# A change to a kernel

A Trainium2 kernel in raw Bass. Each change is traced through the code before it is run; then its result is given, and at the end why.

## The inputs

From the reference program:

~~~python
D_MODEL = 2048
BATCH = 1
SEQ = 512
DEPTH = 1
CHUNK = 64
D_MIX = D_MODEL
ATTN_WIDTH = D_MIX // 2
SSD_WIDTH = D_MIX - ATTN_WIDTH
ATTN_HEAD_DIM = 128
ATTN_Q_HEADS = ATTN_WIDTH // ATTN_HEAD_DIM
ATTN_KV_HEADS = 2
ROPE_THETA = 500000.0
ROPE_PARTIAL_DIV = 4
IDX_HEADS = 16
IDX_HEAD_DIM = 64
IDX_TOPK_MAX = 256
Q_BLOCK = 128
SSD_HEAD_DIM = 64
SSD_HEADS = SSD_WIDTH // SSD_HEAD_DIM
SSD_GROUPS = 4
SSD_HEADS_PER_GROUP = SSD_HEADS // SSD_GROUPS
SSD_STATE = 128
SSD_CONV = 4
SSD_CHUNK = CHUNK
SSD_XBC_WIDTH = SSD_WIDTH + 2 * SSD_GROUPS * SSD_STATE
DEEPNORM_ALPHA = (2.0 * DEPTH) ** 0.25
DEEPNORM_BETA = (8.0 * DEPTH) ** -0.25
LN_EPS = 1e-5
RMS_EPS = 1e-5
IN_WIDTHS = (
    ATTN_Q_HEADS * ATTN_HEAD_DIM,
    ATTN_KV_HEADS * ATTN_HEAD_DIM,
    ATTN_KV_HEADS * ATTN_HEAD_DIM,
    ATTN_WIDTH,
    IDX_HEADS * IDX_HEAD_DIM,
    IDX_HEAD_DIM,
    IDX_HEADS,
    SSD_WIDTH,
    SSD_XBC_WIDTH,
    SSD_HEADS,
)
IN_TOTAL = sum(IN_WIDTHS)
VALUE_COL = 2
def setup_inputs(seed=0):
    out = dict(first_inputs(seed))
    for name, value in second_inputs(seed + 1).items():
        if name != "x":
            out[name + "_2"] = value
    return out
def setup_inputs(seed=0):
    import zlib
    import numpy as np
    out = dict(_drawn_inputs(seed))
    spreads = {}
    factors = {'conv_b': 7.585,
     'ln_b': 3.834,
     'norm1_g_2': 5.291,
     'gm_norm_g_2': 8.0,
     'gm_bs_2': 4.269,
     'q_norm_g_2': 8.0,
     'k_norm_g_2': 8.0,
     'out_norm_g_2': 6.091,
     'norm2_g_2': 4.954,
     'b_group_2': 8.0,
     'b_route_2': 8.0}
    for name, (base, spread) in spreads.items():
        noise = np.random.default_rng([zlib.crc32(name.encode()), seed]).standard_normal(out[name].shape)
        drawn = base * np.exp(spread * noise) if base else spread * noise
        out[name] = __import__('jax').numpy.asarray(drawn.astype(out[name].dtype))
    for name, factor in factors.items():
        out[name] = (out[name] * factor).astype(out[name].dtype)
    return out
~~~

## The kernel

This version passes the check below. Parts that the changes do not touch are left out, as marked.

~~~python
import concourse.bass as bass
from concourse import mybir
from contextlib import ExitStack
import numpy as np
F32 = mybir.dt.float32
I32 = mybir.dt.int32
ALU = mybir.AluOpType
ACT = mybir.ActivationFunctionType
AX = mybir.AxisListType
P = 128
S = 512
D = 2048
TT = S // P
KD = D // P
# ... lines 15 to 31 left out
def host_constants():
# ... lines 33 to 64 left out
    at, cols, out = 0, {}, []
    for name, a in parts.items():
        a = np.ascontiguousarray(a).astype(np.float32)
        cols[name] = (at, at + a.shape[1])
        at += a.shape[1]
        out.append(a)
    return np.concatenate(out, 1), cols
# ... lines 72 to 75 left out
    def do(self, ins, sem=None, value=None):
        if sem is None:
            self.n += 1
            ins.then_inc(self.own, 1)
            self.last = (self.own, self.n)
        else:
            if value is None:
                value = self.counts[sem.name] = self.counts.get(sem.name, 0) + 1
            ins.then_inc(sem, 1)
            self.last = (sem, value)
    def settle(self):
        self.eng.wait_ge(*self.last)
def program(nc, a, out):
    ctx = ExitStack()
    with ctx:
# ... lines 91 to 93 left out
        def sem(name):
            if name not in sems:
                sems[name] = ctx.enter_context(nc.semaphore(name))
            return sems[name]
        RX = sb("RX", [P, 8192])
        RH = sb("RH", [P, 8192])
# ... lines 100 to 103 left out
        cst = sb("cst", [P, CONST.shape[1]])
        C = {k: cst[:, i:j] for k, (i, j) in COLS.items()}
        ident = C["ident"]
# ... lines 107 to 113 stand in the diff
        macc_halves = macc.rearrange("p (h c) -> p h c", h=2)
        mring = RG[:, 2048:6144].rearrange("p (s n) -> p s n", s=2)
        xs = RH[:, 0:4096].rearrange("p (t e) -> p t e", t=TT)
        bfm = RH[:, 4096:6144].rearrange("p (g t) -> p g t", g=SG)
        cfm = RH[:, 6144:8192].rearrange("p (g t) -> p g t", g=SG)
# ... lines 119 to 124 left out
        T_PARTS = {first: [RA[:, b:b + 512].rearrange("p (t e) -> p t e", t=2) for b in (1024, second)] for first, second in ((0, 4096), (1, 9600))}
# ... lines 126 to 134 left out
        qT = RH[:, 0:4096].rearrange("p (h t) -> p h t", h=QH)
        qiT = RH[:, 4096:8192].rearrange("p (h t) -> p h t", h=QH)
# ... lines 137 to 189 left out
        LTs = RA[:, 9728:10240]
# ... lines 191 to 287 left out
        w_in, w_out, w_in2, w_out2 = a["w_in"][0], a["w_out"][0], a["w_in_2"][0], a["w_out_2"][0]
# ... lines 289 to 298 left out
        first = {}
        for n, ch in enumerate(chunks):
            first.setdefault(ch[0], n)
        FAST_X, FAST_OUT = [1, 2, 3] + list(range(first["z"], first["za"])), [first["out"] + 1, first["out"] + 2]
        FAST = FAST_X + FAST_OUT
        Z_AT = first["z"]
        def quarters(c):
            kind, kk = chunks[c][0], chunks[c][4]
            return [(h, n) for h in range(kk // 8) for n in range(1 if kind == "small" else 2)]
        def releases(c):
            return [(1, 1), (0, 1), (0, 0), (1, 0)] if c in FAST else quarters(c)
        loads, load_of, release_of = [], {}, {}
        landed = [0, 0, 0, 0]
        slots_in_turn = [0, 1, 2, 3]
        for c, ch in enumerate(chunks):
            for q in quarters(c):
                s = slots_in_turn[len(loads)]
                landed[s] += 32 if ch[0] in ("small", "out2") else 16
                load_of[c, q] = (s, landed[s])
                loads.append((c, q))
            for q in releases(c):
                release_of[c, q] = len(slots_in_turn) - 3
                slots_in_turn.append(load_of[c, q][0])
        last_release = [max(release_of[x] for x in loads if load_of[x][0] == s) for s in range(4)]
        SEVEN = (("M1", "A11", (0, 0), 0), ("M5", "S1", (0, 1), 1), ("M2", "A12", (1, 0), 0), ("M3", "S4", (1, 1), 1),
                 ("M6", "S2", (0, 1), 2), ("M7", "S3", (0, 0), 3), ("M4", "A22", (1, 0), 0))
        def left(c, name):
            act, sums = (M, sums_out) if c in FAST_OUT else (X, sums_late if c >= Z_AT else sums_x)
# ... lines 327 to 331 left out
        def z_part(c, tokens, columns):
            at = 4 * (c - Z_AT) + 2 * columns
            return Zk[:, 2 * tokens:2 * tokens + 2, at:at + 2, :]
        def quarter(c, q):
            return W[:, load_of[c, q][0], :, :]
# ... lines 337 to 344 left out
        def posts(c):
            kind = chunks[c][0]
            i = c - first[kind]
            if kind == "xbc":
                return [("T", c, j) for j in range(4)] if i < 3 else []
            if kind in ("q", "qi", "q2", "k2"):
# ... lines 351 to 365 stand in the diff
        def at_step(t):
            return Z_AT + t // KD, t % KD
        CUM_AT, ROWS_AT, KI_AT = at_step(3), at_step(5), at_step(6)
        FRONT_AT = {at_step(SSD_FIRST + 2 * i): i for i in range(16)}
        BACK_AT = {at_step(SSD_FIRST + 2 + 2 * i): i for i in range(16)}
        GATED_AT = (first["qi"] + 1, 1)
        STAGES = [list(range(0, 18)), list(range(18, 27))]
        IX_AT = first["q"]
# ... lines 374 to 376 left out
        POST_AT = {(c + 1, 8 if c in FAST else 12): c for c in (first["qi"], first["q"], first["q"] + 1, first["q2"], first["k2"])}
        ZA_AT = first["za"]
# ... lines 379 to 390 left out
        SB_AT = first["va"]
        SCORES_AT, LOGA_AT, SUMS_AT, HEAD_AT, SPATIAL_AT = {1: 0, 7: 1, 13: 2, 19: 3}, {5: 0, 11: 1, 17: 2, 24: 3}, {7: 0, 13: 1, 19: 2, 26: 3}, {11: 0, 18: 1, 23: 2, 30: 3}, 31
        GATED2_AT = (first["out2"], 3)
        FOLD_AT = (first["out2"] + 1, 6)
        TURN_ROWS_AT = {(first["out2"] + 2, 2 + n): (2 * n, 2 * n + 1) for n in range(4)}
        LAST2 = first["out2"] + 3
        WS_TURN_AT = 9
        CHOOSE_AT = [(IX_AT + 1, kt) for kt in (3, 4, 7, 8, 9, 10, 11)] + [(IX_AT + 2, kt) for kt in (1, 2, 3, 7, 8, 9, 10, 11, 13)]
        for kt in range(KD):
# ... lines 400 to 503 left out
        def filled(eng, key):
            b, n = use[key]
            eng.wait_ge(bank_full[b], n + 1)
            return ps[b]
# ... lines 508 to 511 left out
        x_landed = sem("x_landed")
        slot_free = sem("slot_free")
        w_landed = [sem(f"w_landed{i}") for i in range(4)]
# ... lines 515 to 519 left out
        LAST_OUT, FIRST_IN = first["out"] + 3, first["q2"]
# ... lines 521 to 534 left out
        piece_landed = [sem(f"piece{s}") for s in range(14)] + w_landed
# ... lines 536 to 541 left out
        def _(sp):
# ... lines 543 to 555 left out
            by_k = lambda x, v: x[v * D:(v + 3) * D].rearrange("(v p k) -> p v k", v=3, k=KD)
            by_half = lambda x, v: x[v * D:(v + 1) * D].rearrange("(h q j) -> q h j", h=2, j=8)
# ... lines 558 to 561 left out
            SMALL.append((bmod[:, 5, :], a["b_mod_2"][5 * D:6 * D].rearrange("(p k) -> p k", k=KD)))
            SMALL.append((lmod[:, 5, :], a["mod_layer_2"][0, 5 * D:6 * D].rearrange("(p k) -> p k", k=KD)))
# ... lines 564 to 567 left out
            ident_cols = slice(*COLS["ident"])
            sp.dma_start(ident, a["const"][:, ident_cols]).then_inc(sem("ident_landed"), 16)
# ... lines 570 to 574 left out
            def expert_piece(n):
                pos, which = divmod(n, 6)
                e = pos if pos < KEPT else expert_at[0]
                sp.dma_start(pieces[n % PIECES], halves[which][e]).then_inc(piece_landed[n % PIECES], 16)
            n = 0
            for c, q in loads:
                kind, w, col, width, kk, _ = chunks[c]
                h, half = q
# ... lines 583 to 589 stand in the diff
                if kind == "small":
                    sp.dma_start(W[:, s, :, 0:80], rows[:, 8 * h:8 * h + 8, C_KI:C_KI + 80]).then_inc(w_landed[s], 16)
                    sp.dma_start(W[:, s, :, 80:96], rows[:, 8 * h:8 * h + 8, C_DT:C_DT + 16]).then_inc(w_landed[s], 16)
                elif kind == "out2":
                    for part in range(2):
                        at = 4 * (1 - part)
                        sp.dma_start(W[:, s, 4 * part:4 * part + 4, :], rows[:, at:at + 4, col + 256 * half:col + 256 * half + 256]).then_inc(w_landed[s], 16)
                else:
                    at = 8 * (1 - h) if kind == "out" else 8 * h
                    sp.dma_start(W[:, s, :, :], rows[:, at:at + 8, col + 256 * half:col + 256 * half + 256]).then_inc(w_landed[s], 16)
                n += 1
                if (c, q) == (first["out2"] + 1, (0, 1)):
                    filled(sp, ("P", first["ua"], 3))
                    for m in range(0, 4):
                        expert_piece(m)
                if (c, q) == (first["out2"] + 2, (0, 1)):
                    sp.wait_ge(sem("spatial_ready"), 1)
# ... lines 607 to 613 stand in the diff
                    for dst, src in SMALL[1:]:
                        sp.dma_start(dst, src).then_inc(small_landed, 16)
            sp.wait_ge(slot_free, max(last_release[0:2]))
            expert_piece(6)
            expert_piece(7)
            sp.wait_ge(slot_free, max(last_release[2:4]))
            expert_piece(8)
            expert_piece(9)
            sp.wait_ge(slot_free, len(loads))
            expert_piece(10)
            expert_piece(11)
            sp.wait_ge(sem("act_stored"), 48 + 16 * TT)
            expert_piece(12)
            expert_piece(13)
            sp.wait_ge(sem("out_stored"), 16 * TT)
            for n in range(14, 18):
                expert_piece(n)
            for n in range(PIECES, 6 * NE):
                pos, which = divmod(n - PIECES, 6)
                done = last_block[pos] + 1
                if which in (GATE0, UP0):
                    sp.wait_ge(sem("half_up"), done)
                if which in (GATE1, UP1):
                    sp.wait_ge(sem("up_done"), done)
                if which == DOWN0:
                    sp.wait_ge(sem("half_down"), done)
                if which == DOWN1:
                    sp.wait_ge(sem("down_done"), done)
                if n == 6 * KEPT:
                    sp.wait_ge(sem("order_known"), 1)
                if n >= 6 * KEPT and n % 6 == 0:
                    col = STREAM[n // 6]
                    expert_at[0] = sp.value_load(permi[col:col + 1, 0:1], min_val=0, max_val=NE - 1)
                expert_piece(n)
            sp.wait_ge(sem("over_known"), 1)
            over = sp.value_load(nbi[0:1, 0:1], min_val=0, max_val=NOVER - 1)
            with sp.Fori(0, NOVER // 4) as i:
                with sp.If(i * 4 < over):
                    for w in range(4):
                        u = w % 2
                        e = sp.value_load(blki[0:1, bass.ds(i * 4 + w, 1)], min_val=0, max_val=NE - 1)
                        at = OVER_PIECES[w]
                        sp.wait_ge(sem("half_up"), i * 4 + (NST + OVER_FREED[w]))
                        sp.dma_start(pieces[at[GATE0]], wgv[0][e]).then_inc(piece_landed[at[GATE0]], 16)
                        sp.dma_start(pieces[at[UP0]], wuv[0][e]).then_inc(piece_landed[at[UP0]], 16)
                        sp.wait_ge(sem("up_done"), i * 4 + (NST + OVER_FREED[w]))
                        sp.dma_start(pieces[at[GATE1]], wgv[1][e]).then_inc(piece_landed[at[GATE1]], 16)
                        sp.dma_start(pieces[at[UP1]], wuv[1][e]).then_inc(piece_landed[at[UP1]], 16)
                        sp.wait_ge(sem("down_done"), i * 4 + (NST + OVER_FREED[w]))
                        sp.dma_start(pieces[at[DOWN0]], wdv[0][e]).then_inc(piece_landed[at[DOWN0]], 16)
                        sp.dma_start(pieces[at[DOWN1]], wdv[1][e]).then_inc(piece_landed[at[DOWN1]], 16)
        @block.gpsimd
        def _(pool):
# ... lines 667 to 685 left out
            for s in range(6 * KD):
                v, kt = divmod(s, KD)
                if s == MODS_BEFORE_Z:
# ... lines 689 to 695 stand in the diff
            pool.wait_ge(mod_used, 6 * KD)
            pool.dma_start(gmg, bcast_row(a["gm_norm_g_2"][0])).then_inc(sem("late_landed"), 16)
            pool.dma_start(WS, a["gm_ws_2"][0].rearrange("g t q -> t g q")).then_inc(sem("late_landed"), 16)
            pool.wait_ge(sem("spatial_ready"), 1)
            for h in range(2):
                part = slice(1024 * h, 1024 * h + 1024)
                pool.dma_start(WR[:, 8 * h:8 * h + 8, 0:4], a["w_group_2"][0, part].rearrange("(q j) n -> q j n", j=8)).then_inc(sem("router_landed"), 16)
                pool.dma_start(WR[:, 8 * h:8 * h + 8, 4:36], a["w_route_2"][0, part].rearrange("(q j) n -> q j n", j=8)).then_inc(sem("router_landed"), 16)
# ... lines 704 to 750 left out
        def _(pe):
# ... lines 752 to 784 left out
            def logits(u):
                g, i, hh = HALVES[u]
                nk = (i + 1) * P
                if u == 0:
                    for j in range(KVH):
                        pe.wait_ge(*freed(("T", first["kv"], j)))
# ... lines 791 to 809 left out
            def scores(h):
                if h == 0:
                    for jj in range(4):
                        pe.wait_ge(*freed(("T", first["q2"], jj)))
                        pe.wait_ge(*freed(("T", first["k2"], jj)))
# ... lines 815 to 830 left out
            def values(h):
                pe.wait_ge(sem("a_ready"), h + 1)
                bk = claim(("O", h))
                for i in range(TT):
                    for j in range(i + 1):
                        ins = nc.tensor.matmul(bk[:, i * P:(i + 1) * P], tri(ATall, j)[:, (i - j) * P:(i - j + 1) * P], V2[:, j, h * P:(h + 1) * P],
                                               start=j == 0, stop=j == i)
                full(ins, ("O", h))
# ... lines 839 to 845 left out
            def beside(c, kt):
# ... lines 847 to 897 left out
                if (c, kt) == KV_AT:
                    pe.wait_ge(sem("rope_ready"), first["kv"] - first["qi"] + 1)
# ... lines 900 to 908 left out
            def project(c):
                kind, w, col, width, kk, token_major = chunks[c]
                act = {"out": M, "out2": yT}.get(kind, X)
                banks = []
                for kt in range(kk):
                    ka = (kt + 8) % KD if kind == "out" else kt
# ... lines 915 to 919 left out
                    if k == 0:
                        for q in quarters(c):
                            if q[0] == h:
                                s, count = load_of[c, q]
                                pe.wait_ge(w_landed[s], count)
                    if c == 0:
                        pe.wait_ge(*freed(("xT", kt)))
                    for j in range(4):
# ... lines 928 to 930 left out
                        if kind == "small":
                            ins = nc.tensor.matmul(banks[j][:, 0:width], act[:, ka, j * P:(j + 1) * P], quarter(c, (h, 0))[:, k, 0:width],
                                                   start=kt == 0, stop=kt == kk - 1)
                            if k == 7 and j == 3 and kt < kk - 1:
                                ins.then_inc(slot_free, 1)
                        elif token_major:
                            for n in range(2):
                                ins = nc.tensor.matmul(banks[j][:, 256 * n:256 * n + 256], act[:, ka, j * P:(j + 1) * P], quarter(c, (h, n))[:, k, :],
                                                       start=kt == 0 and n == 0, stop=kt == kk - 1, skip_group_check=True)
                                if k == 7 and j == 3 and (n == 0 or kt < kk - 1):
                                    ins.then_inc(slot_free, 1)
                        else:
                            ins = nc.tensor.matmul(banks[j][:, :], quarter(c, (h, j // 2))[:, k, (j % 2) * P:(j % 2 + 1) * P], act[:, kt, :],
                                                   start=kt == 0, stop=kt == kk - 1)
                            if k == 7 and j % 2 and kt < kk - 1:
                                ins.then_inc(slot_free, 1)
                        if kt == kk - 1:
                            full(ins, key)
                            if j == 3:
                                pe.wait_ge(*last[0])
                                pe.sem_inc(slot_free, 1 if token_major else 2)
# ... lines 952 to 954 left out
            def project_seven(c):
                token_major = chunks[c][5]
                kt = 0
                for n, (name, factor, q, _) in enumerate(SEVEN):
                    a = left(c, factor)
                    b = quarter(c, q)
# ... lines 961 to 963 left out
                    if name in ("M1", "M2", "M3"):
                        s, count = load_of[c, q]
                        pe.wait_ge(w_landed[s], count)
                    elif name in ("M5", "M6", "M7"):
                        pe.wait_ge(sem("right_sums"), 3 * FAST.index(c) + ("M5", "M6", "M7").index(name) + 1)
                    for k in range(8):
                        for j in range(2):
                            part, tile = slice(256 * j, 256 * j + 256), slice(j * P, j * P + P)
                            x, y = (a[:, k, tile], b[:, k, :]) if token_major else (b[:, k, tile], a[:, k, :])
                            ins = nc.tensor.matmul(bk[:, part], x, y, start=name not in ("M2", "M3") and k + j == 0, stop=k == 7, skip_group_check=True)
                            if k + j == 0 and name in ("M6", "M7", "M4"):
                                ins.then_inc(slot_free, 1)
                            if k == 7 and j == 1:
                                full(ins, ("P", c, name))
                                if name == "M4":
                                    pe.wait_ge(*last[0])
                                    pe.sem_inc(slot_free, 1)
# ... lines 981 to 983 left out
            def project_tiles(c, between):
                act = {"out": M, "out2": yT}.get(chunks[c][0], X)
                kk = chunks[c][4]
                for j in range(4):
                    bk = claim(("P", c, j))
# ... lines 989 to 1005 stand in the diff
                        pe.sem_inc(slot_free, 1)
                    if (c, j) in MODSUM_TILE:
                        mod_sum(MODSUM_TILE[c, j])
# ... lines 1009 to 1020 left out
            def route_first():
                bk = claim("LT")
                pe.wait_ge(sem("router_folded"), 1)
                for k in range(8):
                    pe.wait_ge(*freed(("hR", k)))
                    lo = 64 * (k % 2)
                    ins = nc.tensor.matmul(bk[lo:lo + 36, :], WR[:, k, :], XP[:, k, :], start=k < 2, stop=False, skip_group_check=True)
                ins.then_inc(sem("first_routed"), 1)
            def route_rows(tt):
                bk = ps[use["LT"][0]]
                for q in range(2):
                    pe.wait_ge(*freed(("hS", tt, q)))
                for j in range(8):
                    lo = 64 * (j % 2)
                    ins = nc.tensor.matmul(bk[lo:lo + 36, tt * P:(tt + 1) * P], WR[:, 8 + j, :], XS[tt % 2][:, j, :], start=False, stop=tt == 3 and j >= 6,
                                           skip_group_check=True)
                if tt < 3:
                    ins.then_inc(sem("rows_routed"), 1)
                else:
                    full(ins, "LT")
# ... lines 1041 to 1051 left out
            def post(c):
                kind = chunks[c][0]
                i = c - first[kind]
                for key in posts(c):
# ... lines 1056 to 1063 left out
                    else:
                        pe.wait_ge(sem("rope_ready"), c - first["qi"] + 1)
                        transposes(key, [T[:, tt, j * P:(j + 1) * P] for tt in range(TT)])
            def index_scores(part):
                pe.wait_ge(sem("index_turned"), 1)
                for m in part:
                    hd, i = IX[m]
                    bk = claim(("IX", i, hd))
                    lo, nk = 64 * (hd % 2), (i + 1) * P
                    full(nc.tensor.matmul(bk[:, 0:nk], qiT[lo:lo + 64, hd // 2, i * P:nk], kiT[lo:lo + 64, 0:nk], start=True, stop=True),
# ... lines 1074 to 1080 left out
            def stage(n):
                for c in STAGES[n]:
                    if c == LAST_OUT:
# ... lines 1084 to 1088 left out
                    elif c in FAST:
# ... lines 1090 to 1095 left out
                    if c in MODSUM:
                        mod_sum(MODSUM[c])
                    if c > STAGES[n][0] and c != IX_AT and c - 1 not in POST_AT.values():
# ... lines 1099 to 1107 stand in the diff
            stage(1)
            turn_rows(3)
            route_rows(2)
            route_rows(3)
            pe.wait_ge(sem("logits_act"), 1)
            pe.wait_ge(sem("logits_dve"), 1)
            for x in range(2):
                bk = claim(("LTT", x))
                rows = slice(64 * x, 64 * x + 36)
                for tt in range(TT):
                    ins = nc.tensor.transpose(bk[:, tt * 36:(tt + 1) * 36], LTs[rows, tt * P:(tt + 1) * P], ident[rows, rows])
                full(ins, ("LTT", x))
            bk = claim("rank")
            pe.wait_ge(sem("choice_ready"), 1)
            nc.tensor.matmul(bk[:, 0:P], C["before"], EM.rearrange("p t e -> p (t e)"), start=True, stop=False, skip_group_check=True)
            for s in range(TT):
                ins = nc.tensor.matmul(bk[:, (s + 1) * NE:P + NE].rearrange("p (t e) -> p t e", e=NE), C["ones"],
                                       EM[:, s, :].unsqueeze(1).to_broadcast([P, TT - s, NE]), start=False, stop=s == TT - 1, skip_group_check=True)
# ... lines 1126 to 1132 left out
            def slots():
                bk = claim("slots")
                pe.wait_ge(sem("onehots_ready"), 1)
                for back, spots in ((0, OS), (2 * NCOL, OSB)):
                    for m in range(8):
                        ins = nc.tensor.matmul(bk[:, back:back + 2 * NCOL], spots[:, m, :], BVW[:, m].rearrange("p v b -> p (v b)"),
                                               start=m == 0, stop=m == 7, skip_group_check=True)
# ... lines 1140 to 1147 left out
            def gate_up(u, h, wg, wu):
                for j in range(8):
                    for lo, w in ((0, wg), (64, wu)):
                        ins = nc.tensor.matmul(ps[2][lo:lo + 64, 0:256], xgT[u][:, j, h, :], w[:, j, :], start=h + j == 0, stop=h + j == 8)
# ... lines 1152 to 1210 left out
                            down(u, m, half_out(n))
        @block.scalar
        def _(act):
# ... lines 1214 to 1221 stand in the diff
                if kt == 7:
                    act.wait_ge(small_landed, 16 * N_SMALL)
                    fn(csil[:, :], ccol[:, :], ACT.Silu, sem("csil_ready"))
# ... lines 1225 to 1235 left out
            def copy_product(c, name, dst):
                take_product(c, name, dst, ACT.Copy)
            def raw(c, tokens, columns):
                return RAWS[c % 2][:, 2 * columns:2 * columns + 2, 256 * tokens:256 * tokens + 256]
            def take_post(c):
                kind = chunks[c][0]
                i = c - first[kind]
                for key in posts(c):
                    j = key[2]
                    bk = filled(act, key)
                    if kind == "xbc":
                        src = bk[:, :].rearrange("p (t e) -> p t e", t=TT)
                        dst = xs[:, :, (4 * i + j) * P:(4 * i + j + 1) * P] if i < 2 else btm[:, :, j * P:(j + 1) * P]
                        fn(dst, src, ACT.Copy, *freed(key))
                    elif kind == "q":
                        fn(qT[:, 4 * i + j, :], bk[:, :], ACT.Copy, *freed(key))
                    elif kind == "qi":
                        fn(qiT[:, 4 * i + j, :], bk[:, :], ACT.Copy, *freed(key))
                    elif kind == "q2":
                        fn(qT2[:, j, :], bk[:, :], ACT.Copy, *freed(key), scale=pack[:, 102:103])
                    elif kind == "k2":
                        fn(kT2[:, j, :], bk[:, :], ACT.Copy, *freed(key), scale=pack[:, 97:98])
# ... lines 1258 to 1304 left out
            def square_part(i, j):
                act.wait_ge(sem("part_ready"), 4 * i + j + 1)
                fn(junk, H[:, j, i * 512:(i + 1) * 512], ACT.Square, accum_out=ss[:, 4 * j + i:4 * j + i + 1])
                st.settle()
                act.sem_inc(sem("part_squared"), 1)
            def take_rows(tt):
# ... lines 1311 to 1314 left out
                fn(XS[tt % 2][:, 0:4, :], bk[:, :].rearrange("p (j t) -> p j t", j=4), ACT.Copy, *freed(key))
# ... lines 1316 to 1320 left out
            def scale_row(tt):
# ... lines 1322 to 1324 left out
                fn(XNs[tt], H[:, tt, :], ACT.Copy, scale=rs[:, 16 + tt:17 + tt])
                st.settle()
                store_row(tt)
            def last_rows():
# ... lines 1329 to 1337 left out
                root_row(2)
                scale_row(2)
                square_part(3, 3)
                take_rows(2)
                root_row(3)
                take_rows(3)
                fn(LTs[0:36, :], filled(act, "LT")[0:36, :], ACT.Copy, sem("logits_act"))
                act.wait_ge(sem("row_scaled"), 1)
                store_row(3)
                for u in range(2):
                    fn(xg[u], C["ones"][:, 0:1].to_broadcast([P, 1024]), ACT.Copy, sem("xg_zero"), scale=0.0)
                for tt in range(TT):
                    act.dma_start(out[0, tt * P:(tt + 1) * P, :], H[:, tt, :]).then_inc(sem("out_stored"), 16)
            def index_relu(part):
                for m in part:
# ... lines 1353 to 1358 left out
            def early_products(c, kt):
# ... lines 1360 to 1368 left out
                if kt == 2:
                    if kind == "out" and FAST_OUT.index(c):
                        act.wait_ge(*freed(("P", c - 1, "M4")))
                    if c - 1 in FAST and kind in ("qi", "q") and chunks[c - 1][0] in ("qi", "q"):
                        act.wait_ge(*freed(("P", c - 1, "M4")))
                    take_product(c, "M1", d12, ACT.Copy)
                if kt == 4:
                    take_product(c, "M5", d22, ACT.Copy)
                if kt == 10 and kind == "z":
                    take_product(c, "M2", z_part(c, 0, 0), ACT.Silu, sem("z_ready"))
                elif kt == 10 and kind != "out":
                    if c == Z_AT + 2:
# ... lines 1381 to 1446 left out
            def load_rows():
                for tt in range(TT):
                    act.dma_start(H[:, tt, :], a["x"][0, tt * P:(tt + 1) * P, :]).then_inc(x_landed, 16)
# ... lines 1450 to 1571 left out
            def standard_row(tt):
# ... lines 1573 to 1575 left out
                fn(H[:, tt, :], H[:, tt, :], ACT.Identity, sem("standard_row"), scale=rs[:, tt:tt + 1], bias=mv[:, tt, 0:1])
            def square_row(tt):
# ... lines 1578 to 1581 left out
                fn(XR[tt], H[:, tt, :], ACT.Square, sem("squares_done"), accum_out=ss[:, tt:tt + 1])
            def normal_row(tt):
# ... lines 1584 to 1586 left out
                fn(XR[tt], H[:, tt, :], ACT.Copy, sem("xn_tile"), scale=ss[:, 8 + tt:9 + tt])
# ... lines 1588 to 1611 left out
            def copy_gu(u):
                nc.scalar.activation(GUs[u], ps[2][:, 0:256], ACT.Copy).then_inc(sem("gu_copied"), 1)
# ... lines 1614 to 1638 left out
        def _(dve):
# ... lines 1640 to 1653 left out
            def mod_steps(n):
                for _ in range(n):
                    s = mod_step[0]
                    vec, kt = divmod(s, KD)
                    dve.wait_ge(mod_landed[s % 2], 16 * (s // 2 + 1))
                    if kt == 0:
                        if s:
                            filled(dve, ("mod", vec - 1))
                        ts(macc, mring[:, s % 2, :], csil[:, kt:kt + 1], None, ALU.mult, s=mod_used)
                    else:
                        st.settle()
                        stt(macc, mring[:, s % 2, :], csil[:, kt:kt + 1], macc, ALU.mult, ALU.add, s=mod_used)
                    mod_step[0] += 1
                    if kt == KD - 1:
                        st.settle()
                        dve.sem_inc(mod_ready, 1)
# ... lines 1670 to 1753 left out
            def mean_row(tt):
                dve.wait_ge(sem("squares_done"), tt + 1)
                inv_mean(rs[:, 4 + tt:5 + tt], ss[:, tt:tt + 1], D, 1e-6, sem("msq_ready"))
# ... lines 1757 to 1778 left out
            def first_sum(c):
                for q in ((0, 0), (0, 1)):
                    s, count = load_of[c, q]
                    dve.wait_ge(w_landed[s], count)
                tt_(quarter(c, (0, 1)), quarter(c, (0, 1)), quarter(c, (0, 0)), ALU.subtract, sem("right_sums"))
            def other_sums(c):
                s, count = load_of[c, (1, 1)]
                dve.wait_ge(w_landed[s], count)
                filled(dve, ("P", c, "M5"))
                dve.wait_ge(sem("right_sums"), 3 * FAST.index(c) + 1)
                b11, b12, b21, b22 = (quarter(c, q) for q in ((0, 0), (0, 1), (1, 0), (1, 1)))
                tt_(b12, b22, b12, ALU.subtract, sem("right_sums"))
                dve.wait_ge(sem("right_sums"), 3 * FAST.index(c) + 2)
# ... lines 1792 to 1828 left out
            def combine_out(c, kt):
# ... lines 1830 to 1851 left out
                if kt == KD:
# ... lines 1853 to 1856 left out
                    for tt in range(TT):
                        st.do(v.bn_stats(bst[:, tt, i, :], H[:, tt, i * 512:(i + 1) * 512]))
            def out_last(c):
                def residual(tt):
                    key = ("P", c, tt)
                    part = H[:, tt, 1536:2048]
                    stt(part, part, ALPHA, filled(dve, key)[:, :], ALU.mult, ALU.add, *freed(key))
                    dve.wait_ge(*st.last)
                    st.do(v.bn_stats(bst[:, tt, 3, :], part))
# ... lines 1866 to 1881 left out
            for kt in range(0, KD, 2):
                st.do(v.tensor_copy(X[:, kt, :], filled(dve, ("xT", kt))[:, :]), *freed(("xT", kt)))
                if kt in MODS_IN_TURNS:
                    if not mod_step[0]:
                        dve.wait_ge(sem("csil_ready"), 1)
                    mod_steps(MODS_IN_TURNS[kt])
# ... lines 1888 to 1894 stand in the diff
            st.settle()
            ts(pack[:, 102:103], pack[:, 96:97], float(DH) ** -0.5, None, ALU.mult)
            def rotate(view, cos, sin, heads, half):
# ... lines 1898 to 1914 left out
            def work(c):
                kind = chunks[c][0]
                i = c - first[kind]
                if kind == "xbc":
                    for j in range(4):
                        if c in FAST:
# ... lines 1921 to 1936 left out
                elif kind == "small":
# ... lines 1938 to 1945 left out
                elif kind in ("q", "kv", "qi"):
                    dve.wait_ge(sem("copied"), c - first["qi"] + 2)
# ... lines 1948 to 1953 left out
                        rotate(T[:, :, 0:256].rearrange("p t (h d) -> p t h d", h=2)[:, :, :, 0:32], "cos_a", "sin_a", 2, 16)
                    else:
                        rotate(T[:, :, :].rearrange("p t (h d) -> p t h d", h=8)[:, :, :, 0:16], "cos_i", "sin_i", 8, 8)
# ... lines 1957 to 1963 stand in the diff
                        stt(part, part, ALPHA, filled(dve, key)[:, :], ALU.mult, ALU.add, *freed(key))
                        st.settle()
                        st.do(v.bn_stats(bst[:, tt, i, :], part))
# ... lines 1967 to 1986 left out
            def add_part(c, tt):
                key = ("P", c, tt)
                cols = slice((c - first["out2"]) * 512, (c - first["out2"] + 1) * 512)
                tt_(gtmp, filled(dve, key)[:, :], gate[:, cols], ALU.mult, *freed(key))
                dve.wait_ge(*freed(key))
                part = H[:, tt, cols]
                tt_(part, part, gtmp, ALU.add, sem("part_ready"))
# ... lines 1994 to 2008 left out
            def mean_row2(tt):
# ... lines 2010 to 2012 left out
                inv_mean(rs[:, 16 + tt:17 + tt], ss[:, 16 + tt:17 + tt], D, 1e-6, sem("row_mean"))
            def last_rows(c):
# ... lines 2015 to 2022 left out
                add_part(c, 3)
                take_rows(2)
                mean_row2(3)
                take_rows(3)
                dve.wait_ge(sem("row_root"), 4)
                ts(XNs[3], H[:, 3, :], rs[:, 19:20], None, ALU.mult, s=sem("row_scaled"))
                st.do(v.tensor_copy(LTs[64:100, :], filled(dve, "LT")[64:100, :]), sem("logits_dve"))
            def heads(x, n=64):
                return x.rearrange("p (h e) -> p h e", e=n)
            def clamp(i):
                c, g = divmod(i, SG)
                dve.wait_ge(sem(f"steps_landed{i % 3}"), 16 * (i // 3 + 1))
                for r in range(SR):
# ... lines 2036 to 2046 left out
            def back(i):
                c, g = divmod(i, SG)
                cols = slice(g * 256, (g + 1) * 256)
# ... lines 2050 to 2052 left out
                y = xs[:, c, cols]
# ... lines 2054 to 2060 left out
                if i < 12:
                    hs = Hst[:, cols]
# ... lines 2063 to 2136 left out
            def softplus(h):
# ... lines 2138 to 2140 left out
                for j in range(4):
                    part = tri(SPall, j)[:, 0:P]
# ... lines 2143 to 2173 left out
            def gate_spatial():
                dve.wait_ge(sem("copied"), 10)
                for tt in range(TT):
                    key = ("SPG", tt)
                    bk = filled(dve, key)
                    for g in range(4):
                        cols = slice(g * P, (g + 1) * P)
# ... lines 2181 to 2196 left out
            def stage(n):
                for c in STAGES[n]:
# ... lines 2199 to 2213 left out
                    if c == SB_AT + 1:
# ... lines 2215 to 2217 left out
                        softplus(3)
                        scale_head(2)
                        take_values(3)
# ... lines 2221 to 2227 stand in the diff
                        dve.wait_ge(sem("cum_exp"), 1)
                    if c > STAGES[n][0] and c - 1 in LATE_WORK:
                        work(c - 1)
                    if c == first["small"]:
                        sum_left_rest(Z_AT)
                    if c == first["out"]:
# ... lines 2234 to 2239 left out
                    for kt in range(KD):
                        if c in FAST and kt == 5:
                            other_sums(c)
                        if c in FAST and kt in (8, 11, 13):
                            (combine_out if c in FAST_OUT else combine)(c, kt)
                        if (c, kt) in MODSUM_AT:
                            mod_take(MODSUM_AT[c, kt])
# ... lines 2247 to 2257 left out
                        if (c, kt) == (Z_AT + 2, 9):
# ... lines 2259 to 2263 left out
                        mod_steps(MODS_AT.get((c, kt), 0))
                    if c == ZA_AT + 1:
                        gate_heads(1)
                    if c in FAST:
                        (combine_out if c in FAST_OUT else combine)(c, KD)
                    if c in MODSUM:
                        mod_take(MODSUM[c])
                    if c == LAST_OUT:
                        out_last(c)
# ... lines 2273 to 2282 stand in the diff
            dve.wait_ge(sem("row_root"), 4)
            for x, half in enumerate((L, L2)):
                turned = filled(dve, ("LTT", x))[:, 0:144].rearrange("p (t e) -> p t e", t=TT)
# ... lines 2286 to 2349 left out
            def index_columns(found, key, lo, hi):
                cols = slice(lo, hi)
# ... lines 2352 to 2402 left out
            def take_turned(w, taken):
                for n in range(2):
                    part = slice(4 * n, 4 * n + 4)
# ... lines 2406 to 2413 left out
            def take_y(u, weight):
                for n in range(2):
                    part = slice(n * 512, (n + 1) * 512)
# ... lines 2417 to 2520 left out
~~~

## The check

Each version is built for the chip and then run in the instruction-level simulator with its race detector on. The run must end, and the outputs must be finite and agree with the reference within bounds. A version can fail by a data race, a semaphore race, a deadlock, NaN or inf, wrong values, a read of memory that it has not written, or a refusal by the build. The simulator fills memory that was never written with NaN and refuses most reads of bytes that still belong to an earlier tile.

## Change 1, to the kernel above

~~~diff
--- before.py
+++ after.py
@@ -107,7 +107,7 @@
         ps = [ctx.enter_context(nc.psum_tensor(f"bank{i}", [P, 512], F32)) for i in range(8)]
         X = RX[:, :].rearrange("p (k t) -> p k t", k=KD)
         H = RH[:, :].rearrange("p (t d) -> p t d", t=TT)
-        Hx = RH[:, :].rearrange("p (t q k) -> p t k q", t=TT, k=KD)
+        Hx = RH[:, :].rearrange("p (t k q) -> p t k q", t=TT, k=KD)
         M = RM[:, :].rearrange("p (k t) -> p k t", k=KD)
         W = RW[:, :].rearrange("p (s k n) -> p s k n", s=4, k=8)
         macc = RG[:, 0:2048]
@@ -351,15 +351,14 @@
                 return [("T", c, j) for j in range(4)]
             return []
         MODS_IN_TURNS = {6: 2, 8: 2, 10: 2, 12: 2}
-        MODS_AFTER_TURNS = 4
-        MODS_AT = {(1, 7): 2, (1, 13): 2, (2, 7): 2, (2, 9): 2, (2, 13): 2, (3, 7): 2, (3, 9): 2, (3, 13): 2,
+        MODS_AT = {(1, 6): 2, (1, 8): 2, (1, 10): 2, (1, 14): 2, (2, 7): 2, (2, 9): 2, (2, 12): 1, (2, 14): 1, (3, 7): 2, (3, 9): 2, (3, 12): 1, (3, 14): 1,
                    (12, 1): 1, (12, 3): 1, (12, 5): 1, (12, 7): 1, (12, 10): 1, (12, 12): 1, (12, 14): 1,
                    (13, 1): 1, (13, 3): 1, (13, 5): 1, (13, 7): 1, (13, 9): 1, (13, 11): 1, (13, 13): 1, (13, 15): 1,
                    (14, 7): 2, (14, 10): 2, (14, 13): 1,
                    (15, 7): 2, (15, 9): 2, (15, 11): 2, (15, 13): 2, (16, 7): 2, (16, 9): 2, (16, 11): 2, (16, 13): 2,
-                   (18, 15): 10, (19, 7): 6, (19, 12): 5, (20, 15): 11}
-        MODS_BEFORE_Z = sum(MODS_IN_TURNS.values()) + MODS_AFTER_TURNS + sum(n for (c, _), n in MODS_AT.items() if c < Z_AT)
-        MODSUM_AT = {(2, 4): 0, (12, 9): 1, (15, 4): 2, (19, 10): 4}
+                   (18, 15): 7, (19, 5): 3, (19, 7): 3, (19, 9): 3, (19, 13): 3, (20, 15): 13}
+        MODS_BEFORE_Z = sum(MODS_IN_TURNS.values()) + sum(n for (c, _), n in MODS_AT.items() if c < Z_AT)
+        MODSUM_AT = {(2, 4): 0, (12, 9): 1, (15, 4): 2, (19, 11): 4}
         MODSUM_TILE = {(18, 1): 3}
         MODSUM = {20: 5}
         SSD_FIRST = 8
@@ -583,7 +582,7 @@
                 s, _ = load_of[c, q]
                 if n >= 4:
                     sp.wait_ge(slot_free, n - 3)
-                if kk == 16 and w.tensor.name != a["w_out"].tensor.name:
+                if w.tensor.name == a["w_in_2"].tensor.name:
                     rows = w.rearrange("(p k) n -> p k n", k=KD)
                 else:
                     rows = w.rearrange("(k p) n -> p k n", p=P)
@@ -607,7 +606,7 @@
                     for m in range(4, 6):
                         expert_piece(m)
                 if n == 2:
-                    sp.wait_ge(x_landed, 16 * TT)
+                    sp.wait_ge(x_landed, 16)
                     rest = slice(ident_cols.stop, None)
                     sp.dma_start(cst[:, rest], a["const"][:, rest]).then_inc(sem("const_landed"), 16)
                 if n == 4:
@@ -689,7 +688,7 @@
                     groups()
                     filled(pool, ("P", ZA_AT - 1, "M7"))
                 if s == 0:
-                    pool.wait_ge(x_landed, 16 * TT)
+                    pool.wait_ge(x_landed, 16)
                 if s >= 2:
                     pool.wait_ge(mod_used, s - 1)
                 pool.dma_start(mring[:, s % 2, :], wm[:, kt, v * D:(v + 1) * D]).then_inc(mod_landed[s % 2], 16)
@@ -989,17 +988,18 @@
                     if c == FIRST_IN:
                         for q in range(4):
                             pe.wait_ge(*freed(("hT", j, q)))
-                    for kt in range(kk):
-                        ka = (kt + 8) % KD if c == LAST_OUT else kt
-                        h, k = divmod(kt, 8)
-                        for n in range(2):
-                            if j == 0 and k == 0:
-                                s, count = load_of[c, (h, n)]
-                                pe.wait_ge(w_landed[s], count)
-                            ins = nc.tensor.matmul(bk[:, 256 * n:256 * n + 256], act[:, ka, j * P:(j + 1) * P], quarter(c, (h, n))[:, k, :],
-                                                   start=kt == 0 and n == 0, stop=kt == kk - 1, skip_group_check=True)
-                            if j == 3 and k == 7 and (n == 0 or kt < kk - 1):
-                                ins.then_inc(slot_free, 1)
+                    for q in quarters(c):
+                        h, n = q
+                        if j == 0:
+                            s, count = load_of[c, q]
+                            pe.wait_ge(w_landed[s], count)
+                        for k in range(8):
+                            kt = 8 * h + k
+                            ka = (kt + 8) % KD if c == LAST_OUT else kt
+                            ins = nc.tensor.matmul(bk[:, 256 * n:256 * n + 256], act[:, ka, j * P:(j + 1) * P], quarter(c, q)[:, k, :],
+                                                   start=q == (0, 0) and k == 0, stop=kt == kk - 1, skip_group_check=True)
+                        if j == 3 and q != quarters(c)[-1]:
+                            ins.then_inc(slot_free, 1)
                     full(ins, ("P", c, j))
                     if j == 3:
                         pe.wait_ge(*last[0])
@@ -1099,9 +1099,10 @@
                         post(c - 1)
                 post(STAGES[n][-1])
             def turn_x(kt):
+                if kt % 4 == 0:
+                    pe.wait_ge(*((sem("x_part"), 16 * (kt // 4 + 1)) if kt < 12 else (x_landed, 16)))
                 transposes(("xT", kt), [Hx[:, tt, kt, :] for tt in range(TT)])
             pe.wait_ge(sem("ident_landed"), 16)
-            pe.wait_ge(x_landed, 16 * TT)
             for kt in range(4):
                 turn_x(kt)
             stage(0)
@@ -1214,8 +1215,10 @@
             st = Steps(act, sem("act_done"))
             def fn(dst, src, func, s=None, v=None, **kw):
                 st.do(nc.scalar.activation(dst, src, func, **kw), s, v)
-            for tt in range(TT):
-                act.dma_start(H[:, tt, :], a["x"][0, tt * P:(tt + 1) * P, :]).then_inc(x_landed, 16)
+            x_rows = a["x"][0].rearrange("(t p) d -> p t d", p=P)
+            for part in range(4):
+                cols = slice(512 * part, 512 * part + 512)
+                act.dma_start(H[:, :, cols], x_rows[:, :, cols]).then_inc(sem("x_part") if part < 3 else x_landed, 16)
             for kt in range(1, KD, 2):
                 bk = filled(act, ("xT", kt))
                 fn(X[:, kt, :], bk[:, :], ACT.Copy, *freed(("xT", kt)))
@@ -1888,7 +1891,7 @@
             dve.wait_ge(*freed(("xT", KD - 2)))
             dve.wait_ge(*freed(("xT", KD - 1)))
             sum_left(1)
-            mod_steps(MODS_AFTER_TURNS)
+            first_sum(1)
             dve.wait_ge(sem("const_landed"), 16)
             dve.wait_ge(small_landed, 16 * N_SMALL)
             st.do(v.tensor_copy(pack[:, 0:102], filled(dve, "pack")[:, 0:102]), *freed("pack"))
@@ -1957,7 +1960,7 @@
                     dve.sem_inc(sem("rope_ready"), 1)
                 elif kind == "out":
                     if i == 0:
-                        dve.wait_ge(x_landed, 32 * TT)
+                        dve.wait_ge(x_landed, 16 + 16 * TT)
                     for tt in range(TT):
                         key = ("P", c, tt)
                         part = H[:, tt, i * 512:(i + 1) * 512]
@@ -2221,7 +2224,7 @@
                         scale_head(3)
                         gate_spatial()
                         continue
-                    if c in FAST and c >= Z_AT:
+                    if c in FAST and c >= Z_AT and c - 1 not in (first["small"], first["out"]):
                         first_sum(c)
                     if c == Z_AT:
                         take_sums()
@@ -2273,10 +2276,12 @@
                     elif c == LAST2:
                         last_rows(c)
                     elif chunks[c][0] == "xbc":
-                        if c + 1 in FAST:
+                        if 1 < c + 1 < first["small"]:
                             first_sum(c + 1)
                         work(c)
                     elif c not in LATE_WORK and c not in FAST_OUT:
+                        if c in (first["small"], first["out"]):
+                            first_sum(c + 1)
                         work(c)
             stage(0)
             stage(1)
~~~

### Trace

1. The hunks, in the diff's order.
   - `Hx`: feature order on RH goes from `(q k)` to `(k q)`.
   - `MODS_IN_TURNS`/`MODS_AT`/`MODSUM_AT`: schedule of the 96 mod steps over macc, mring, `mod_used`, `mod_ready`.
   - SP weight load: `(p k)` rows now only for `w_in_2`.
   - SP and pool: `x_landed` wait 64 becomes 16.
   - `project_tiles`: loop order over quarters, W slots, `slot_free`, bank `("P", c, j)`.
   - `turn_x`: waits on `x_part` or `x_landed` every four kt.
   - ACT: four column DMAs into H in place of four row DMAs.
   - DVE: `first_sum(1)` in place of four mod steps.
   - `out` work: `x_landed` 128 becomes 80.
   - Stage: placement of `first_sum` for chunks 5 and 15 (`right_sums`).

2. Layout. Does the contraction index still match? The old X tile kt held features q*16+kt, paired with rows `(p k)`. The new `Hx[:, tt, kt, :]` holds features kt*128+q, and `w_in` now loads as `(k p)`, row kt*128+p. These match. `w_out` was excluded from `(p k)` by name and stays `(k p)`. For out2, the loader's `rows[:, at:at + 4, ...]` ignores h, so kk is 8 and the old test already gave `(k p)`. `w_in_2` keeps `(p k)`. The source of the `hT` transposes is left out; nothing printed shows them using `Hx`.

3. Mod steps. Old before Z: 8+4+4+6+6 = 28. New: 8 in turns, 8 in chunk 1, 6 in chunk 2, 6 in chunk 3, again 28. Chunks 12 and 13 give 15 (43), chunk 14 gives 5 (48), chunks 15 and 16 give 16 (64), chunk 18 gives 7 (71), chunk 19 gives 3+3+3+3 (83), chunk 20 gives 13 (96). The total closes.

4. Are vectors complete at each sum? Vector 0 needs 16: 8+8 by (1,14), before (2,4). Vector 1 needs 32: 28 plus (12,1),(12,3),(12,5),(12,7), before (12,9). Vector 2 has 48 before (15,4), and vector 3 has 64 before tile (18,1). Vector 4 has 64+7+9 = 80 after (19,9), before the sum at (19,11), and step 80 comes at (19,13). Vector 5 reaches 96 at (20,15). In each case the next vector's first step, which waits on `filled(dve, ("mod", vec - 1))`, comes after the sum. No cycle appears here.

5. `project_tiles`. For j=0, q=(0,0),(0,1),(1,0),(1,1), each wait precedes its eight matmuls. `start` is true only at (0,0), k=0. That clears the bank bits; the 256 columns of n=1 then find clear bits, overwrite, and accumulate through h=1. The Trainium skill's PSUM page allows disjoint columns with only the first matmul flagged. Releases at j=3 are three increments plus the final `pe.sem_inc(slot_free, 1)`, four in `quarters` order as before. For kk=8 it is one plus one. The counts agree with `release_of`, and j=3 is the last reader of each slot.

6. Sums of W. `FAST` is 1, 2, 3, the chunks from Z_AT up to za, and the two middle out chunks. `first_sum(1)` now runs before stage 0. The xbc branch does c+1 = 2 and 3, since `1 < c + 1 < first["small"]`. The chunks after small and after the first out chunk are summed at the end of those chunks and excluded at their own start. Each is summed once, in `FAST` order, so `3 * FAST.index(c)` still fits. `LATE_WORK` is left out, so membership of those two chunks is not visible.

7. Could `first_sum(1)` hang? It waits for loads n=4 and n=5, which need `slot_free` 1 and 2. Those are raised by chunk 0 at kt=7, after xT tiles that DVE and ACT have already released. The `pack` copy follows on DVE, and no printed PE wait before kt=7 needs it. For the chunk after small, the first two loads need releases up to the previous xbc chunk's M4. For the second out chunk they need its predecessor's kt=7 releases. Neither needs the `work` behind it.

8. The x load totals. The last column DMA raises `x_landed` by 16 and `load_rows` adds 64, so 80 is the full total and the `out` wait is satisfiable. The SP and pool waits on 16 only delay issue; neither reads H afterwards. Each DMA has shape [128, 4, 512] on both sides, inside H.

9. The piecewise waits. ACT issues parts 0, 1, 2 back to back, each `.then_inc(sem("x_part"), 16)`, with no wait between them. PE runs `pe.wait_ge(sem("x_part"), 16 * (kt // 4 + 1))`: 16 at kt=0, 32 at kt=4, 48 at kt=8. Which increments can meet 16? All three DMAs are in flight on one semaphore. Each contributes up to 16 separate +1 writes from SDMA engines that finish independently. Ten engines through part 0 plus six increments from part 1 make 16 while six engines' shares of columns 0:512 are still unwritten.

10. Does queue order close that? The Trainium skill's DMA page says completion is not FIFO per issuing engine. It also says that two DMAs in flight sharing one semaphore can pass a wait early with stale partitions, and calls for one semaphore per in-flight slot. So the common ACT queue supplies no order. kt=4's wait at 32 has the same exposure through part 2. The wait at 48 is the full total and sound; `x_landed` at 16 has only part 3 in flight, also sound, but comes too late for kt 0 to 7. The replaced line waited for all 64 before any transpose.

11. Do other shared semaphores behave this way? `mod_landed[s % 2]` has one DMA in flight per buffer through `mod_used`. `w_landed[s]` is held by `slot_free`, and the two-DMA cases wait for their total. `small_landed` is waited at its total. The intermediate waits on `x_part` are therefore a new kind of access here.

12. Weighing. Layout, mod counts, quarter order and sum order agree on the printed lines. The outstanding fault is at the first transposes: the waits for 16 and 32 on `x_part` can be met by increments of different DMAs. It is a semaphore ambiguity first, with the unordered read of H as its consequence. The expected outcome is a semaphore race; the remaining doubt is whether the detector takes DMAs of one queue as ordered.

Verdict before the run: it fails with a semaphore race (chance of passing: 30 in 100).

### Result

The version failed with a semaphore race.

~~~text
SemaphoreRace: PE (I-1979) waits for semaphore $176 x_part >= 16, which can be met by Activation (I-9114) (incremented it to 16) and also by Activation (I-9116) (incremented it to 48): on hardware the wait may pass after either.
~~~

## Trying a fix

Steps 9 and 10 found this fault: PE's wait for 16 on $176 `x_part` can be met by I-9114 or I-9116, and the wait for 32 has the same slip. The build has too few free semaphores for one per part, so each part must land before the next counts.

~~~diff
--- before.py
+++ after.py
@@ -1219,4 +1219,6 @@
             for part in range(4):
                 cols = slice(512 * part, 512 * part + 512)
+                if part in (1, 2):
+                    act.wait_ge(sem("x_part"), 16 * part)
                 act.dma_start(H[:, :, cols], x_rows[:, :, cols]).then_inc(sem("x_part") if part < 3 else x_landed, 16)
             for kt in range(1, KD, 2):
~~~

Part 1 is issued only after part 0 has brought `x_part` to 16, and part 2 only after 32. Increments beyond a PE wait are then ordered after those it counted. Totals stay 48 and 80, and no semaphore is added. The two ACT waits depend only on DMAs already issued, so they add no cycle. The remaining risk is a fault hidden in left-out uses of `Hx` or in the moved `first_sum`. Chance of passing: 84 in 100.

The patched version passed the check.

The patched version passed; it was not run on a chip. The patch cures the fault but adds more order than separate counts would need: parts 0, 1 and 2 no longer overlap, and ACT stalls before it issues part 1 and part 2, while PE's piecewise waits stay. Part 3 is not held behind part 2. "The build has too few free semaphores" rests on no printed line or printed result. The same edit mends the wait for 32; no other printed place needs it.

## Why change 1 failed

The deciding rule is in the Trainium skill's DMA page: completion is not FIFO per issuing engine, so two DMAs in flight on one semaphore can pass a wait for part of the total early. An increment that such a wait does not count must be ordered after the wait or after the increments it counts. Before the change, `pe.wait_ge(x_landed, 16 * TT)` waited for the full count of the four row DMAs issued at the start. A chip would be exposed to transposes of unwritten H data (not run).

The trace in hindsight. The forecast was right. Step 9 decided it by counting which increments can meet 16, and step 10 rejected queue order as protection. Recounted: 28 mod steps before Z and 96 in all, `x_landed` 16 + 64 = 80, `x_part` 48. The result settles step 12's doubt: the checker does not take DMAs of one queue as completing in order. The message does not name the wait for 32. Step 6 rested on the left-out `LATE_WORK`, step 2 on the left-out `hT` source; the patched version passed with both as they were, so neither hid a fault that the check finds.

To carry over. When one load is split into several DMAs so that a reader can start early, check for each wait for part of the total that every increment it does not count is ordered after the wait or after the increments it counts. One issuing queue does not give that order.
